# A change to a kernel

A Trainium2 kernel in raw Bass. Each change is traced through the code before it is run; then its result is given, and at the end why.

## The inputs

From the reference program:

~~~python
D_MODEL = 1024
BATCH = 1
SEQ = 512
DEPTH = 2
N_MIXERS = 2
N_A_LAYERS = (DEPTH + N_MIXERS - 1) // N_MIXERS
N_B_LAYERS = DEPTH // N_MIXERS
D_FF = 4 * D_MODEL
RMS_EPS = 1e-6
ROPE_THETA = 10000.0
N_MOD = 6
D_RNN = 1280
LRU_BLOCKS = 5
LRU_BLOCK = D_RNN // LRU_BLOCKS
CONV_WIDTH = 4
LRU_C = 8.0
N_HEADS = 16
HEAD_DIM = D_MODEL // N_HEADS
KV_DIM = HEAD_DIM
IDX_HEADS = 8
IDX_DIM = 64
TOPK_MAX = 256
Q_BLOCK = 128
B_WIDTHS = (N_HEADS * HEAD_DIM, KV_DIM, KV_DIM, IDX_HEADS * IDX_DIM, IDX_DIM, IDX_HEADS)
B_IN = sum(B_WIDTHS)
B_SPLITS = tuple(int(v) for v in np.cumsum(B_WIDTHS)[:-1])
GRID_W = 64
CTX_LEN = 256
NORM_EPS = 1e-6
GDN_HEADS = 8
GDN_DK = 64
GDN_DV = 64
GDN_CONV = 5
GDN_CHUNK = 64
GDN_QK_W = GDN_HEADS * GDN_DK
GDN_V_W = GDN_HEADS * GDN_DV
MLA_HEADS = 8
MLA_NOPE = 64
MLA_ROPE = 32
MLA_V = 64
MLA_Q_LORA = 256
MLA_KV_LORA = 128
NA_HEADS = 8
NA_DIM = 64
NA_WIN_H = 8
NA_WIN_W = 16
NA_W = NA_HEADS * NA_DIM
GQA_HEADS = 8
GQA_KV_HEADS = 2
def setup_inputs(seed=0):
    out = dict(first_inputs(seed))
    for name, value in second_inputs(seed + 1).items():
        if name != "x":
            out[name + "_2"] = value
    return out
def setup_inputs(seed=0):
    import zlib
    import numpy as np
    out = dict(_drawn_inputs(seed))
    spreads = {}
    factors = {'norm_mix_g': 3.137,
     'norm_ffn_g': 3.414,
     'a_conv_b': 3.861,
     'a_gate_r_b': 8.0,
     'a_gate_i_b': 8.0,
     'b_q_norm_g': 8.0,
     'b_k_norm_g': 8.0,
     'b_mod_2': 6.067,
     'g_pre_mix_2': 5.113,
     'g_post_mix_2': 7.026,
     'g_pre_ffn_2': 4.87,
     'g_post_ffn_2': 21.812,
     'gdn_a_log_2': 3.469,
     'gdn_out_norm_2': 8.0,
     'mla_q_norm_2': 8.0,
     'mla_w_q_up_2': 3.057,
     'mla_kv_norm_2': 8.0,
     'na_rpb_2': 64.0,
     'gqa_q_norm_2': 21.572,
     'gqa_k_norm_2': 8.0}
    for name, (base, spread) in spreads.items():
        noise = np.random.default_rng([zlib.crc32(name.encode()), seed]).standard_normal(out[name].shape)
        drawn = base * np.exp(spread * noise) if base else spread * noise
        out[name] = jnp.asarray(drawn.astype(out[name].dtype))
    for name, factor in factors.items():
        out[name] = (out[name] * factor).astype(out[name].dtype)
    return out
~~~

## The kernel

This version passes the check below. Parts that the changes do not touch are left out, as marked.

~~~python
from contextlib import ExitStack
import numpy as np
import concourse.bass as bass
from concourse import mybir
F32 = mybir.dt.float32
F32R = mybir.dt.float32r
ALU = mybir.AluOpType
ACT = mybir.ActivationFunctionType
AXX = mybir.AxisListType.X
S, C, ST = 512, 256, 768
NEG = -1.0e30
GONE = -3.0e38
PANEL = 32
NSLOT = 2
SBW = 53000
GROUP = 8
# ... lines 17 to 72 left out
CONSTS = {}
# ... lines 74 to 92 left out
    def rot(base, head, half, n=128):
# ... lines 94 to 113 left out
    col = p % 64
# ... lines 115 to 139 left out
    def up(self, *events):
        self.n += self.step
        for ev in events:
            self.when[ev] = self.n
        return self.sem, self.step
    def now(self):
        return self.sem, self.n
# ... lines 147 to 152 left out
    def at(self, *event):
        for s in self.all:
            if event in s.when:
                return s.sem, s.when[event]
        assert Stage.counting, (self.name, event)
        return self.pe.sem, 0
# ... lines 159 to 164 left out
    def wait_ge(self, sem, value):
        if value > self.had.get(id(sem), 0):
            self.e.wait_ge(sem, value)
            self.had[id(sem)] = value
# ... lines 169 to 171 left out
        self.mm, self.tr = e.matmul, e.transpose
# ... lines 173 to 179 left out
        self.tt, self.ts, self.cp, self.memset = e.tensor_tensor, e.tensor_scalar, e.tensor_copy, e.memset
# ... lines 181 to 183 left out
        self.stt, self.rec, self.red = e.scalar_tensor_tensor, e.reciprocal, e.tensor_reduce
        self.ttr, self.max8, self.replace8, self.scan = e.tensor_tensor_reduce, e.max, e.match_replace, e.tensor_tensor_scan
# ... lines 186 to 191 left out
def col(x, w=128):
    return slice(x * w, (x + 1) * w)
def par(y):
    return slice(64 * y, 64 * y + 64)
# ... lines 196 to 251 left out
    def done(self, name, k, m, n=1):
# ... lines 253 to 256 left out
    def __init__(self, st, jobs, alloc_tiles, d_ada, sems, early=()):
        self.st, self.jobs, self.d_ada, self.sems, self.early = st, jobs, d_ada, sems, early
# ... lines 259 to 282 left out
        _, conds, bias, MOD = self.jobs[j]
# ... lines 284 to 298 left out
def program(nc, d_w, d_ada, d_const, d_rope, d_par, d_cond, d_rpb, d_x, d_ctx, d_out):
    with ExitStack() as es:
        with nc.sbuf_tensor("SB", [128, SBW], F32) as SB:
            pass
        PSB = es.enter_context(nc.psum_tensor("PSB", [128, 8 * 512], F32))
        pos = [0]
        def sem(name):
            return es.enter_context(nc.semaphore(name))
# ... lines 307 to 311 left out
        def tiles(n, w):
            a = alloc(n * w)
            return [a[:, i * w:(i + 1) * w] for i in range(n)]
        cst, parm = alloc(NCONST), alloc(NPARAM)
        K = {n: cst[:, o:o + w] for n, (o, w) in CONSTS.items()}
        Pm = {n: parm[:, o:o + w] for n, (o, w) in PARAMS.items()}
        ident, ones = K["ident"], K["ones"]
        x0 = pos[0] = -(-pos[0] // 64) * 64
        X = tiles(8, S)
# ... lines 321 to 336 left out
        banks = [PSB[:, i * 512:(i + 1) * 512] for i in range(8)]
# ... lines 338 to 340 left out
        with ExitStack() as panel_groups:
            panel_groups.enter_context(nc.sbuf_tensor("below_panels", [128, w0], F32))
            WSR = [panel_groups.enter_context(nc.sbuf_tensor(f"WSR{j}", [128, GROUP * 128], F32R))
                   for j in range(NSLOT * PANEL // GROUP)]
        es.enter_context(nc.sbuf_tensor("kept", [128, arena0], F32))
# ... lines 346 to 368 left out
        def rounded_tiles(name, n, w, at=None):
# ... lines 370 to 373 left out
            with ExitStack() as below:
                if at > arena0:
                    below.enter_context(nc.sbuf_tensor(f"{name}_below", [128, at - arena0], F32))
                t = below.enter_context(nc.sbuf_tensor(name, [128, n * w], F32R))
            return [(t[:, i * w:(i + 1) * w].bitcast(F32), t[:, i * w:(i + 1) * w]) for i in range(n)]
        def stage(name, at=arena0):
# ... lines 380 to 399 left out
        def modulation(st, jobs, early=()):
            return Modulation(st, jobs, tiles, d_ada, ada_landed, early)
        def mod_jobs(i, cs, first=0, end=12):
            m = len(cs)
            MOD = MOD1[:, 48 * i:48 * i + 48] if i < 2 else MOD2[:, 96 * (i - 2):96 * (i - 2) + 96]
# ... lines 405 to 418 left out
        def linear(e, st, g0, ring, name, mts, nkt, xs, chunks, ready, m=128, each=None, free=0):
# ... lines 420 to 456 left out
            def act(self, e, A, j):
                if j < self.groups:
                    p, t, (hf, hr, lr) = self.group(j)
                    e.wait_ge(*W.landed(p))
                    if j >= len(self.bufs):
                        e.wait_ge(*self.st.at("group_used", j - len(self.bufs)))
                    e.act(hr, t, ACT.Copy).then_inc(*A.up(("hi", j)))
            def pool(self, e, G, j):
                if j < self.groups:
                    p, t, (hf, hr, lr) = self.group(j)
                    e.wait_ge(*W.landed(p))
                    e.wait_ge(*self.st.at("hi", j))
                    end = self.first + (j + 1) * GROUP
                    done = [("panel", p)] if end % PANEL == 0 or end >= self.first + len(self.of) else []
                    e.tt(lr, t, hf, ALU.subtract).then_inc(*G.up(("lo", j), *done))
# ... lines 472 to 483 left out
            def pool(self, e, G, j):
                if j < self.groups:
                    _, t, (hf, hr, lr) = self.group(j)
                    e.wait_ge(*self.st.at("hi", j))
                    e.tt(lr, t, hf, ALU.subtract).then_inc(*G.up(("lo", j)))
# ... lines 489 to 494 left out
        def linear3(e, st, g0, ring, sp, name, mts, ks, xs, chunks, ready, each=None, free=0):
# ... lines 496 to 541 left out
        def turn3(e, st, g0, ring, sp, name, mts, ks, xs, chunks, ready):
            for c, (lo, n) in enumerate(chunks):
                for x, k in enumerate(ks):
                    for w in ready(x, lo):
                        e.wait_ge(*w)
                    for i, mt in enumerate(mts):
# ... lines 548 to 558 left out
                        done = ([("mm", g)] if last else []) + (used if c == len(chunks) - 1 else [])
# ... lines 560 to 564 left out
        def inv_rms(e, A, r, lo, n, waits, key, count=1024.0):
# ... lines 566 to 578 left out
        def rglru(mod):
# ... lines 580 to 618 left out
            def pe(e):
# ... lines 620 to 633 left out
                for f, name in gates:
                    for k in range(2):
# ... lines 636 to 640 left out
                        done = [("mm", g)] if k else []
# ... lines 642 to 801 left out
        def add_square(v, D, st, acc, t, mt, lo=0, n=S):
# ... lines 803 to 827 left out
        def ffn1(i, mod):
# ... lines 829 to 837 left out
            first, second = [row(0)], [row(1), row(2)]
# ... lines 839 to 881 left out
            def act(e):
# ... lines 883 to 894 left out
                for q in quarters:
                    for mt in range(8):
# ... lines 897 to 903 left out
                        ps = banks[ring[g % 4]]
# ... lines 905 to 925 left out
            def dve(v):
# ... lines 927 to 940 left out
                for q in quarters:
                    for mt in range(8):
                        u = 8 * q + mt
                        ps = banks[ring[g % 4]]
# ... lines 945 to 960 left out
            def pool(e):
                for j in range(hv.groups):
                    hv.pool(e, G, j)
                    if j == 1:
                        after(e, st)
            return sp, pe, act, dve, pool
        class QueryParts:
            def __init__(self, st, n, nqb, queries, slots, ready):
                self.st, self.n, self.nqb, self.queries, self.slots, self.ready = st, n, nqb, queries, slots, ready
            def act(self, e, A, h):
                if h < self.n:
                    y = par(h % 2)
                    for w in self.ready(h):
                        e.wait_ge(*w)
                    if h >= 4:
                        e.wait_ge(*self.st.at("score", 2 * self.nqb * (h // 2 - 1) - 1))
                    e.act(self.slots(h)[0][1][y, :], self.queries(h)[y, :], ACT.Copy).then_inc(*A.up(("q_hi", h)))
            def dve(self, v, D, h):
                if h < self.n:
                    y, other = par(h % 2), par(1 - h % 2)
# ... lines 981 to 987 left out
        class Attention:
            def __init__(self, st, npairs, nqb, passes, V, nkeys, mask, out, q_ready, u0=0, parts=None, rest=None):
                self.st, self.npairs, self.nqb, self.passes, self.V, self.parts = st, npairs, nqb, passes, V, parts
                self.nkeys, self.mask, self.out, self.q_ready, self.rest = nkeys, mask, out, q_ready, rest
                self.u0 = u0
# ... lines 993 to 1015 stand in the diff
                for i, s, _, t, pair, _ in self.steps():
                    if hook:
# ... lines 1018 to 1025 stand in the diff
                            e.wait_ge(*wq)
                        for lo in range(0, nk, 512):
                            n = min(512, nk - lo)
                            steps = self.passes(h, b, lo, n)
                            for x, (q, k) in enumerate(steps):
                                e.mm(ps[:, lo:lo + n], q, k, x == 0, x == len(steps) - 1).then_inc(*P.up(("score", s)))
                    if t is not None:
                        nk = self.nkeys(self.items[t][2])
                        e.wait_ge(*st.at("p_scaled", t))
                        for lo in range(0, nk, 512):
                            n = min(512, nk - lo)
# ... lines 1037 to 1057 stand in the diff
                for i, s, _, t, _, done in self.steps():
                    if hook:
                        u = hook(i, u)
                    if done is not None:
                        p, b0, end = self.chunks[done]
# ... lines 1063 to 1097 stand in the diff
                for i, s, x, t, _, done in self.steps():
                    if hook:
                        u = hook(i, u)
                    if self.parts and s is not None and s % self.nqb == 2:
# ... lines 1102 to 1114 stand in the diff
                            v.red(mx, ps[:, 0:nk], AXX, ALU.max, negate=True).then_inc(*D.up(("neg_max", s)))
                        else:
# ... lines 1117 to 1151 stand in the diff
                self.SQ, self.RST = SQ, RST
                self.uses = [(i, c) for i in range(len(xs)) for c in range(len(chunks(i)))]
            def bank(self, i, c):
# ... lines 1155 to 1164 left out
            def pe(self, e, P, i):
                st, sq = self.st, self.SQ[i % len(self.SQ)]
                for c, (lo, n) in enumerate(self.chunks(i)):
# ... lines 1168 to 1171 left out
                    e.mm(b[:, 0:n], K["bd64"], sq[:, lo:lo + n]).then_inc(*P.up(("head_sum", i), ("head_sum", i, c)))
            def act(self, e, A, i):
                st, r = self.st, self.RST[i % len(self.RST)]
                if i >= len(self.RST):
                    e.wait_ge(*st.at("normed", i - len(self.RST)))
                for c, (lo, n) in enumerate(self.chunks(i)):
                    b, _ = self.bank(i, c)
                    e.wait_ge(*st.at("head_sum", i, c))
                    e.act(r[:, lo:lo + n], b[:, 0:n], ACT.Ln, scale=1.0 / self.count, bias=K["eps"]).then_inc(
                        *A.up(("head_ln", i, c)))
                    e.wait_ge(*A.now())
                    e.act(r[:, lo:lo + n], r[:, lo:lo + n], ACT.Exp, scale=-0.5).then_inc(*A.up(("head_rms", i, c)))
# ... lines 1184 to 1204 left out
            def act(self, e, A, i):
                st = self.st
                e.wait_ge(*st.at("turn", i))
                if i >= len(self.T):
                    e.wait_ge(*st.at("turned", i - len(self.T)))
                e.act(self.T[i % len(self.T)], self.b, ACT.Copy).then_inc(*A.up(("turn_sin", i)))
            def pool(self, e, G, i, copied=False):
                st, x = self.st, self.xs[i][:, 0:S]
                e.wait_ge(*st.at("turn", i))
                e.tt(x, x, self.cos, ALU.mult).then_inc(*G.up())
                e.wait_ge(*G.now())
                e.wait_ge(*st.at("turn_sin", i))
                if copied:
                    t = self.T[i % len(self.T)]
                    e.tt(t, t, self.sin, ALU.mult).then_inc(*G.up())
                    e.wait_ge(*G.now())
                e.tt(x, x, self.T[i % len(self.T)], ALU.add).then_inc(*G.up(("turned", i)))
# ... lines 1222 to 1229 left out
        def squares_act(e, A, st, mt, x, acc, SQ, lo=0, n=S):
# ... lines 1231 to 1233 left out
        def dsa(mod):
# ... lines 1235 to 1241 left out
            RP = tiles(2, S)
# ... lines 1243 to 1247 left out
            HQ, HR, RT = tiles(3, S), tiles(2, S), tiles(2, S)
            scratch = pos[0]
# ... lines 1250 to 1256 left out
            rot = Rotation(st, banks[7], RT, RP[0], RP[1], [dst[t] for t in order],
# ... lines 1258 to 1263 left out
            att = Attention(st, 8, 4,
# ... lines 1265 to 1278 left out
            def scores_pe(e, b):
                nk = 128 * (b + 1)
# ... lines 1281 to 1288 left out
            def pe(e):
# ... lines 1290 to 1320 left out
                def last_queries(i, u):
                    if i < 2:
                        hn.pe(e, P, 7 + i)
                    if i < 4:
                        rot.pe(e, P, 10 + i)
                    if i == 3:
                        e.wait_ge(*st.at("head_ln", 8, 0))
                    elif i == 4:
                        e.wait_ge(*st.at("turn_sin", 13))
                    return u
# ... lines 1331 to 1333 left out
            def act(e):
# ... lines 1335 to 1350 left out
                for s in range(9):
# ... lines 1352 to 1358 left out
                    if s < 3:
                        nk = 128 * (s + 2)
# ... lines 1361 to 1374 left out
                def last_queries(i, u):
                    if i < 2:
                        hn.act(e, A, 7 + i)
                    if i < 4:
                        rot.act(e, A, 10 + i)
                    if i == 8:
                        hv.act(e, A, 18)
                    return u
# ... lines 1383 to 1402 left out
            def dve(v):
# ... lines 1404 to 1413 left out
                for s in range(9):
                    if s >= 2:
                        hn.dve(v, D, s - 2)
                    if s < 3:
                        b, nk = s + 1, 128 * (s + 2)
# ... lines 1419 to 1435 left out
                def last_queries(i, u):
                    if 1 <= i < 3:
                        hn.dve(v, D, 6 + i)
                    return u
# ... lines 1440 to 1447 left out
            def pool(e):
# ... lines 1449 to 1456 left out
                rot.pool(e, G, 0)
                for y in range(2):
                    e.wait_ge(*st.at("turned", 0))
                    e.wait_ge(*G.now())
                    e.cp(KIZ[y][par(y), :], KI[par(y), :]).then_inc(*G.up(("index_key", y)))
# ... lines 1462 to 1464 left out
                for i in range(1, 4):
                    rot.pool(e, G, i)
                    hv.pool(e, G, i + 5)
                rot.pool(e, G, 4)
                for b in range(4):
                    e.wait_ge(*st.at("vw", b))
                    e.ts(VW[b][:, 64:72], VW[b][:, 64:72], 8.0 ** -0.5, None, ALU.mult).then_inc(*G.up(("vw_scaled", b)))
                for s in range(9):
                    if s == 3:
                        rot.pool(e, G, 5, True)
                        e.wait_ge(*st.at("turned", 5))
                        e.cp(KH_R, KK).then_inc(*G.up())
                        e.wait_ge(*G.now())
                        e.tt(KL_R, KK, KH, ALU.subtract).then_inc(*G.up(("key",)))
# ... lines 1479 to 1487 stand in the diff
        def pre2_dve(v, D, i, m, gname, s_sc, H, both, gl, gc):
            g = Pm[gname][:, 8 * i:8 * i + 8]
# ... lines 1490 to 1534 left out
            def act(self, e, A):
                st = self.st
                for lo, n, _, w in self.todo:
                    inv_rms(e, A, self.pbanks[w][:, 0:n], lo, n, [st.at("post_sum", w)], "post")
                if self.following:
                    for j in range(2):
                        ahead_act(e, self.following, j)
                if self.more:
                    for lo, n, xs, w in self.todo:
                        for f in range(8):
                            e.wait_ge(*st.at("added", w, f))
                            e.act(self.Y[f][:, lo:lo + n], xs[f], ACT.Square).then_inc(*A.up(("post_square", w, f)))
                        inv_rms(e, A, rx(lo, n), lo, n, [st.at("next_sum", w)], "next")
# ... lines 1548 to 1562 left out
            def pool(self, e, G):
                st = self.st
                for lo, n, xs, w in self.todo:
                    for f in (1, 3, 5, 7):
                        e.wait_ge(*st.at("post_scaled", w, f))
                        e.tt(xs[f], xs[f], self.Y[f][:, lo:lo + n], ALU.add).then_inc(*G.up(("added", w, f)))
        def even(m):
# ... lines 1570 to 1582 left out
            GG, z, z2, mx, spx, GL, ea = alloc(96), alloc(96), alloc(96), alloc(96), alloc(96), alloc(96), alloc(16)
# ... lines 1584 to 1631 left out
            def act(e):
# ... lines 1633 to 1635 left out
                for mt in range(20):
# ... lines 1637 to 1649 left out
                    for c, (lo, n) in enumerate(BOTH):
                        g = 2 * mt + c
                        ps = banks[ring[g % 6]][:, 0:n]
# ... lines 1653 to 1683 left out
            def dve(v):
# ... lines 1685 to 1688 left out
                for mt in range(16):
                    if 3 <= mt < 11:
                        hn.dve(v, D, mt - 3)
                    for c, (lo, n) in enumerate(BOTH):
                        g = 2 * mt + c
                        ps = banks[ring[g % 6]][:, 0:n]
# ... lines 1695 to 1729 left out
            def pool(e):
                after(e, st)
                for x, pd in enumerate(PADS):
                    for y, lo in enumerate((0, 514, 516, 774)):
                        e.memset(pd[:, lo:lo + 2], 0.0).then_inc(*G.up(("pad", 4 * x + y)))
            return (sp, pe, act, dve, pool), (QKV, GT, MIXb, RAW, AB, mark, spill_landed)
        gdn_front = {}
        def mla(QKV, GT, MIXb, RAW, AB, mark, spill_landed):
# ... lines 1738 to 1742 left out
            T, rq, rk = tiles(3, S), alloc(ST), alloc(ST)
            QK = [[(XREG[:, a:a + ST], XREG[:, a + ST:a + 2 * ST]) for a in (4 * ST * y, 4 * ST * y + 2 * ST)]
                  for y in range(2)]
            RT = tiles(2, S)
            att = Attention(st, 4, 6,
                            lambda h, b, l, n: [(QK[(h // 2) % 2][h % 2][0][0:96, col(b)],
                                                 QK[(h // 2) % 2][h % 2][1][0:96, (0 if b < 4 else S) + l:(0 if b < 4 else S) + l + n])],
                            lambda h, b, j: VT[(0 if b < 4 else 4) + j][:, h * 64:h * 64 + 64],
# ... lines 1751 to 1757 stand in the diff
                for h in range(8):
                    panels(e, "qup", 1, h)
                    panels(e, "kvk", 0, h)
                gdn_front["sp"](e)
            def project_pe(e, h, u):
                qh, kh = QK[h // 2 % 2][h % 2]
                for c in range(2):
                    if u + c >= 2:
                        e.wait_ge(*st.at("tbank", u + c - 2))
                for k in range(2):
                    t, landed = W.tile("qup", k, h)
                    e.wait_ge(*landed)
                    for c, (lo, n) in enumerate(BOTH):
                        done = [("transposed", u + c)] if k else []
                        e.mm(tb[(u + c) % 2][0:96, 0:n], t[:, 0:96], QD[k][:, lo:lo + n], k == 0, k == 1).then_inc(
                            *P.up(*done, *(W.done("qup", k, h) if c else [])))
# ... lines 1774 to 1776 left out
                for c, (lo, n) in enumerate(BOTH):
                    e.wait_ge(*st.at("tbank", u + c - 2))
                    e.mm(tb[(u + c) % 2][0:64, 0:n], t[:, 0:64], KVD[:, lo:lo + n]).then_inc(
                        *P.up(("transposed", u + c), *(W.done("kvk", 0, h) if c else [])))
                u += 2
                e.wait_ge(*st.at("tbank", u - 2))
                e.wait_ge(*st.at("q", h, 0))
                e.mm(tb[u % 2][0:96, 0:S], K["rot32"][0:96, 0:96], qh[0:96, 0:S]).then_inc(*P.up(("transposed", u), ("q_turn", h)))
# ... lines 1785 to 1802 left out
            def project_pool(e, h):
                q = QK[h // 2 % 2][h % 2][0][64:96, 0:S]
                e.wait_ge(*st.at("q_turn", h))
                e.tt(q, q, K["cosM"][64:96, :], ALU.mult).then_inc(*G.up())
                e.wait_ge(*G.now())
                e.wait_ge(*st.at("q_sin", h))
                e.tt(q, q, RT[h % 2][64:96, :], ALU.add).then_inc(*G.up(("q_turned", h)))
            def hooked(project, front):
                def hook(i, u):
                    p, r = divmod(i, 12)
                    front(i)
                    return project(2 * (p + 1) + r // 4 - 1, u) if p < 3 and r in (4, 8) else u
# ... lines 1815 to 1862 left out
            def dve(v):
# ... lines 1864 to 1880 left out
                att.dve(v, hooked(lambda h, x: project_dve(v, h, x), lambda i: gdn_front["dve"](v, i)))
            def pool(e):
# ... lines 1883 to 1887 left out
                e.tt(k, k, K["cosM"][64:96, :], ALU.mult).then_inc(*G.up())
# ... lines 1889 to 1892 left out
                for y in range(2):
                    for hh in range(2):
                        e.cp(QK[y][hh][1][64:96, :], KPE[64:96, :]).then_inc(*G.up(("k_pe", 2 * y + hh)))
                e.wait_ge(*G.now())
                for j in range(4):
                    x = QD[j % 2][:, 0:S] if j < 2 else QD[j % 2][:, S:ST]
# ... lines 1899 to 1907 stand in the diff
            P, A, D, G = st.all
            QT, KT, VT_ = QKV[0:4], QKV[4:8], QKV[8:12]
            O = [Ob[:, b * 512:(b + 1) * 512] for b in range(6)]
            KB, KB1, KZ, DEC = alloc(512), alloc(512), tiles(2, 512), alloc(1024)
            SS = tiles(2, 512)
            VB, KD, U, TQ = (tiles(2, 512) for _ in range(4))
            AT = tiles(2, 1024)
            Y = tiles(4, 512)
            BLK, INV = ([RX[par(d), i * 256:(i + 1) * 256] for d in range(2)] for i in range(2))
            OUTER = [RX[par(d), 512:576] for d in range(2)]
# ... lines 1918 to 1921 left out
            mst = stages[stages.index(st) - 1]
# ... lines 1923 to 1977 left out
            def chunk_of(tile_, c):
                first = qkv0 + tile_ * ST
# ... lines 1980 to 1998 left out
            def gates_in(e, n):
# ... lines 2000 to 2008 left out
                for y in range(2):
                    e.load(kb(n)[par(y), :], gate_rows[1, u, y * 512:(y + 1) * 512].partition_broadcast(64)).then_inc(beta_in[d], 16)
            def blocks_sp(e, n):
                d = n % 2
                e.wait_ge(*st.at("mt", n, 1))
                for b in range(8):
                    e.load(blocks[d, :, b].rearrange("m r c -> r m c"), g3(MTd[d])[col(b, 16), :, col(b, 16)]).then_inc(blocks_out[d], 16)
# ... lines 2016 to 2019 left out
            def inverse_sp(e, n):
# ... lines 2021 to 2025 left out
                for b in range(8):
                    e.load(g3(DTd[d])[col(b, 16), :, col(b, 16)], inverses[d, :, b].rearrange("m r c -> r m c")).then_inc(inverse_in[d], 16)
            def kk_pe(e, n, y):
                free(e, n, "kk", y)
                e.wait_ge(*st.at("key_beta", n))
                e.wait_ge(*st.at("key_rows", n, y))
                for x in range(4):
                    e.mm(bank(n, "kk", y)[:, col(x)], KZ[y][:, col(x)], kb(n)[:, col(x)]).then_inc(*P.up(("kk", n, y)))
            def front_pe(e, i):
                if i == 48:
                    for y in range(2):
                        e.wait_ge(*mst.at("score_read", 42 + y))
                        kk_pe(e, 0, y)
            def pe(e):
                e.wait_ge(later_landed, 16)
                def kk(n, y):
                    if n < 12:
                        kk_pe(e, n, y)
                def kq(n, y):
                    if n < 12:
                        d, c, cl, j0 = chunk(n)
                        free(e, n, "kq", y)
                        for x in range(4):
                            e.mm(bank(n, "kq", y)[:, col(x)], KZ[y][:, col(x)], QT[x][:, cl]).then_inc(*P.up(("kq", n, y)))
                def tokens(n, i):
                    if n < 12:
                        d, c, cl, j0 = chunk(n)
                        free(e, n, "tok", i)
                        for f in range(4):
                            e.tr(bank(n, "tok", i)[:, col(f)], (KT, VT_)[i][f][:, cl], ident).then_inc(*P.up(("tok_T", n, i)))
                def out(b):
                    free(e, "out", b)
                    e.wait_ge(*st.at("o_normed", b))
                    for f in range(4):
                        e.tr(bank("out", b)[:, col(f)], O[b][:, col(f)], ident).then_inc(*P.up(("o_T", b)))
# ... lines 2061 to 2159 left out
            def act(e):
# ... lines 2161 to 2182 left out
                for n in range(12):
# ... lines 2184 to 2206 left out
                    e.act(U[d], bank(n, "u"), ACT.Copy).then_inc(*A.up(("u", n), ("read", n, "u")))
# ... lines 2208 to 2214 left out
            def decay_arg_dve(v, n):
                d, c, cl, j0 = chunk(n)
                v.wait_ge(decay_in[d], 16 * (n // 2 + 1))
                v.tt(g3(dec(n)), g3(dec(n)), K[("negF", "negB")[d]].unsqueeze(1).broadcast_to([128, 8, 128]), ALU.add).then_inc(
# ... lines 2219 to 2226 left out
                    v.wait_ge(*st.at("md", n - 2, y, 6))
                v.tt(MT[2 * d + y], bank(n, "kk", y), dec(n)[:, y * 512:(y + 1) * 512], ALU.mult).then_inc(
                    *D.up(("mt", n, y), ("read", n, "kk", y)))
            def front_dve(v, i):
                if i in (40, 42):
                    decay_arg_dve(v, (i - 40) // 2)
                elif i == 50:
                    products_dve(v, 0, 0)
                    products_dve(v, 0, 1)
            def dve(v):
                v.wait_ge(later_landed, 16)
                def decay_arg(n):
                    if n < 12:
# ... lines 2240 to 2243 left out
                def scores(n, y):
                    if n < 12:
                        d = n % 2
                        v.wait_ge(*st.at("kq", n, y))
                        if n >= 2:
                            v.wait_ge(*st.at("o_sum", n - 2))
                        av = AT[d].rearrange("p (x two c) -> p x two c", two=2, c=128)[:, :, y, :]
                        v.tt(av, g3(bank(n, "kq", y)), g3(dec(n)[:, y * 512:(y + 1) * 512]), ALU.mult).then_inc(
                            *D.up(("at", n, y), ("read", n, "kq", y)))
# ... lines 2253 to 2356 left out
            def inverse_pool(e, n):
                if n < 12:
# ... lines 2359 to 2362 left out
                    if n == 0:
                        e.wait_ge(*mst.at("score", 47))
# ... lines 2365 to 2373 left out
                    for k in range(15, 0, -1) if d == 0 else range(15):
# ... lines 2375 to 2377 left out
                        e.wait_ge(*G.now())
                        e.tt(t, a3[:, r, k:k + 1].broadcast_to(shape), x3[:, k:k + 1, c].broadcast_to(shape), ALU.mult).then_inc(*G.up())
# ... lines 2380 to 2391 stand in the diff
                    if n < 12:
                        inverse_pool(e, n)
# ... lines 2394 to 2396 left out
                for n in range(12):
                    d, c, cl, j0 = chunk(n)
                    inverse(n + 1)
                    if n >= 2:
                        e.wait_ge(*st.at("past", n))
                        e.wait_ge(*st.at("vb", n))
                        e.tt(VB[d], VB[d], U[d], ALU.subtract).then_inc(*G.up(("rest", n)))
# ... lines 2404 to 2409 left out
        def even_out(m, QKV, MIXb, at, spill_landed):
# ... lines 2411 to 2413 left out
            Y = tiles(8, ST)
            acc, SQ = alloc(ST), tiles(2, S)
# ... lines 2416 to 2427 left out
            def act(e):
                after(e, st)
                for mt in range(8):
                    for c, (lo, n) in enumerate(BOTH):
                        g = 2 * mt + c
                        y = Y[mt][:, lo:lo + n]
                        e.wait_ge(*st.at("mm", g))
                        e.act(y, banks[ring[g % 6]][:, 0:n], ACT.Copy).then_inc(*A.up(("bank", g)))
                        e.wait_ge(*A.now())
                        squares2_act(e, A, st, mt, c, lo, n, y, acc, SQ)
                post.act(e, A)
# ... lines 2439 to 2445 left out
            def pool(e):
                after(e, st)
                e.wait_ge(spill_landed, 32)
                post.pool(e, G)
# ... lines 2450 to 2559 left out
            def pool(e):
                for j in range(hv.groups):
                    hv.pool(e, G, j)
                    if j == 1:
                        after(e, st)
                post.pool(e, G)
            return sp, pe, act, dve, pool
        def odd(m):
# ... lines 2568 to 2580 left out
            RP, GK = tiles(2, S), tiles(2, ST)
# ... lines 2582 to 2585 left out
            rot = Rotation(st, banks[7], tiles(2, S), RP[0], RP[1], xs, lambda i: st.at("normed", i))
# ... lines 2587 to 2590 left out
            first = {}
# ... lines 2592 to 2633 left out
            def act(e):
                after(e, st)
                pre2_act(e, A, st, m, 0, H, True)
                for g, (mt, c, lo, n) in enumerate(groups):
                    if c == 0 and mt >= 10:
                        hn.act(e, A, mt - 10)
                    ps = banks[ring[g % 6]][:, 0:n]
# ... lines 2641 to 2661 left out
            def dve(v):
# ... lines 2663 to 2666 left out
                for g, (mt, c, lo, n) in enumerate(groups):
                    if 4 <= mt < 8:
                        ps = banks[ring[g % 6]][:, 0:n]
# ... lines 2670 to 2702 left out
        def odd_attention(OUT, QP, parts, NKP, NV, GKP, GV, mark):
# ... lines 2704 to 2713 left out
            att = Attention(st, 8, 4, passes,
# ... lines 2715 to 2717 left out
                            lambda h, b: (512, TB[h % 4][:, (6 - 2 * b) * 64:(14 - 2 * b) * 64], [st.at("bias", h)]) if h < 8 else None,
# ... lines 2719 to 2727 left out
            def pe(e):
                after(e, st)
                att.pe(e)
            def act(e):
                after(e, st)
                att.act(e)
            def dve(v):
                after(v, st)
                att.dve(v)
            def pool(e):
                after(e, st)
                for y in range(2):
                    rows = par(1 - y)
                    e.ts(QP[2 * y + 5][1][rows, :].rearrange("p (x c) -> p x c", c=128),
# ... lines 2742 to 2751 stand in the diff
            P, A, D, G = st.all
            acc, SQ = alloc(S), tiles(2, S)
# ... lines 2754 to 2763 left out
            def act(e):
                after(e, st)
                for mt in range(8):
                    e.wait_ge(*st.at("mm", mt))
                    e.act(Y[mt], banks[ring[mt % 6]], ACT.Copy).then_inc(*A.up(("bank", mt)))
                    e.wait_ge(*A.now())
                    squares2_act(e, A, st, mt, 0, 0, S, Y[mt], acc, SQ)
                post.act(e, A)
# ... lines 2772 to 2776 left out
            def pool(e):
                after(e, st)
                post.pool(e, G)
            return sp, pe, act, dve, pool
        m2 = [[(part(MOD2[:, 96 * i:96 * i + 96], s, 2, 0), part(MOD2[:, 96 * i:96 * i + 96], s, 2, 1))
# ... lines 2782 to 2815 left out
        for st in stages:
# ... lines 2817 to 2839 left out
    up, kv = a["mla_w_q_up_2"][0], a["mla_w_kv_up_2"][0].reshape(128, 8, 128)
# ... lines 2841 to 2896 left out
        for col in range(64):
# ... lines 2898 to 2921 left out
~~~

## The check

Each version is built for the chip and then run in the instruction-level simulator with its race detector on. The run must end, and the outputs must be finite and agree with the reference within bounds. A version can fail by a data race, a semaphore race, a deadlock, NaN or inf, wrong values, a read of memory that it has not written, or a refusal by the build. The simulator fills memory that was never written with NaN and refuses most reads of bytes that still belong to an earlier tile.

## Change 1, to the kernel above

~~~diff
--- before.py
+++ after.py
@@ -993,23 +993,26 @@
                 self.items = [(p, hh, b) for p in range(npairs) for b in range(nqb) for hh in range(2)]
                 self.chunks = [(p, b0, min(nqb, b0 + 4)) for p in range(npairs) for b0 in range(0, nqb, 4)]
                 widest = max(nkeys(b) for b in range(nqb))
-                self.score_banks = [PSB[:, 0:1024], PSB[:, 1024:2048]] if widest > 512 else banks[0:4]
-                self.SB_, self.PT, self.ST_ = tiles(3, widest), tiles(4, widest), tiles(6, 8)
+                self.score_at = [0, 1024] if widest > 512 else [0, 512, 1024, 1536]
+                self.SB_, self.PT, self.ST_ = tiles(4, widest), tiles(3, widest), tiles(6, 8)
                 self.tbanks, self.obanks = banks[4:6], banks[6:8]
             def steps(self):
                 n = len(self.items)
-                for i in range(n + 4):
-                    pair = (i - 4) // 2 if i >= 4 and i % 2 == 0 and i - 4 < n else None
+                for i in range(n + 5):
+                    pair = (i - 5) // 2 if i >= 5 and i % 2 and i - 5 < n else None
                     done = None
-                    if i >= 5 and i % 2:
-                        p, _, b = self.items[i - 5]
+                    if i >= 6 and i % 2 == 0:
+                        p, _, b = self.items[i - 6]
                         done = next((k for k, (cp, _, end) in enumerate(self.chunks) if cp == p and end == b + 1), None)
-                    yield i, i if i < n else None, i - 1 if 1 <= i <= n else None, i - 2 if 2 <= i <= n + 1 else None, pair, done
+                    yield i, i if i < n else None, i - 1 if 1 <= i <= n else None, i - 3 if 3 <= i <= n + 2 else None, pair, done
+            def scores(self, s, nk):
+                at = self.score_at[s % len(self.score_at)]
+                return PSB[:, at:at + nk]
             def chunk_of(self, p, b):
                 return next(k for k, (cp, b0, end) in enumerate(self.chunks) if cp == p and b0 <= b < end)
             def scratch(self, i):
                 sc = self.ST_[i % 6]
-                return [sc[:, j:j + 1] for j in range(5)]
+                return [sc[:, j:j + 1] for j in range(4)]
             def pe(self, e, hook=None):
                 st, P = self.st, self.st.pe
                 u = self.u0
@@ -1018,8 +1021,8 @@
                         u = hook(i, u)
                     if s is not None:
                         p, hh, b = self.items[s]
-                        h, nk, ns = 2 * p + hh, self.nkeys(b), len(self.score_banks)
-                        ps = self.score_banks[s % ns]
+                        h, nk, ns = 2 * p + hh, self.nkeys(b), len(self.score_at)
+                        ps = self.scores(s, nk)
                         if s >= ns:
                             e.wait_ge(*st.at("score_read", s - ns))
                         for wq in self.q_ready(h):
@@ -1037,21 +1040,21 @@
                             if u >= 2:
                                 e.wait_ge(*st.at("tbank", u - 2))
                             for j in range(0, n, 128):
-                                e.tr(self.tbanks[u % 2][:, j:j + 128], self.SB_[t % 3][:, lo + j:lo + j + 128], ident).then_inc(
+                                e.tr(self.tbanks[u % 2][:, j:j + 128], self.SB_[t % 4][:, lo + j:lo + j + 128], ident).then_inc(
                                     *P.up(("transposed", u), ("p_read", t)))
                             u += 1
                     if pair is not None:
                         p, _, b = self.items[2 * pair]
                         k, nt = self.chunk_of(p, b), self.nkeys(b) // 128
-                        if k >= 2:
-                            e.wait_ge(*st.at("attended", k - 2))
+                        if k >= len(self.obanks):
+                            e.wait_ge(*st.at("attended", k - len(self.obanks)))
                         for hh in range(2):
                             e.wait_ge(*st.at("p_T", 2 * pair + hh))
                         at = (b - self.chunks[k][1]) * 128
                         for j in range(nt):
                             for hh in range(2):
-                                e.mm(self.obanks[k % 2][par(hh), at:at + 128], self.V(2 * p + hh, b, j),
-                                     self.PT[(2 * pair + hh) % 4][:, col(j)], j == 0, j == nt - 1).then_inc(*P.up(("value", pair)))
+                                e.mm(self.obanks[k % len(self.obanks)][par(hh), at:at + 128], self.V(2 * p + hh, b, j),
+                                     self.PT[(2 * pair + hh) % 3][:, col(j)], j == 0, j == nt - 1).then_inc(*P.up(("value", pair)))
             def act(self, e, hook=None):
                 st, A = self.st, self.st.act
                 u = self.u0
@@ -1063,35 +1066,32 @@
                         n = (end - b0) * 128
                         e.wait_ge(*st.at("value", (p * self.nqb + end) - 1))
                         ahead = [] if self.rest else [("attended", done)]
-                        e.act(self.out(p)[:, b0 * 128:b0 * 128 + n], self.obanks[done % 2][:, 0:n], ACT.Copy).then_inc(
+                        e.act(self.out(p)[:, b0 * 128:b0 * 128 + n], self.obanks[done % len(self.obanks)][:, 0:n], ACT.Copy).then_inc(
                             *A.up(("out_hi", done), *ahead))
                     if t is not None:
                         nk = self.nkeys(self.items[t][2])
                         for lo in range(0, nk, 512):
                             n = min(512, nk - lo)
                             e.wait_ge(*st.at("transposed", u))
-                            if t >= 4:
-                                e.wait_ge(*st.at("value", t // 2 - 2))
-                            e.act(self.PT[t % 4][:, lo:lo + n], self.tbanks[u % 2][:, 0:n], ACT.Copy).then_inc(*A.up(("tbank", u), ("p_T", t)))
+                            if t >= 3:
+                                e.wait_ge(*st.at("value", (t - 3) // 2))
+                            e.act(self.PT[t % 3][:, lo:lo + n], self.tbanks[u % 2][:, 0:n], ACT.Copy).then_inc(*A.up(("tbank", u), ("p_T", t)))
                             u += 1
                     if self.parts and s is not None and s % self.nqb == 0:
                         self.parts.act(e, A, s // self.nqb + 2)
                     if s is not None:
                         p, hh, b = self.items[s]
-                        h, nk, ps = 2 * p + hh, self.nkeys(b), self.score_banks[s % len(self.score_banks)]
-                        mx, m2, s1, s2, rc = self.scratch(s)
-                        pb = self.SB_[s % 3]
+                        h, nk, ps = 2 * p + hh, self.nkeys(b), self.scores(s, self.nkeys(b))
+                        mx, m2, s1, rc = self.scratch(s)
+                        pb = self.SB_[s % 4]
                         n = self.mask(h, b)
                         e.wait_ge(*st.at("neg_max", s))
-                        if s >= 3:
-                            e.wait_ge(*st.at("p_read", s - 3))
+                        if s >= 4:
+                            e.wait_ge(*st.at("p_read", s - 4))
                         if n is None:
                             e.act(pb[:, 0:nk], ps[:, 0:nk], ACT.Exp, bias=mx, accum_out=s1).then_inc(*A.up(("exp", s), ("score_read", s)))
                         else:
-                            n = n[0]
-                            e.act(pb[:, 0:n], pb[:, 0:n], ACT.Exp, bias=mx, accum_out=s1).then_inc(*A.up(("exp", s)))
-                            if n < nk:
-                                e.act(pb[:, n:nk], ps[:, n:nk], ACT.Exp, bias=mx, accum_out=s2).then_inc(*A.up(("exp", s), ("score_read", s)))
+                            e.act(pb[:, 0:nk], pb[:, 0:nk], ACT.Exp, bias=mx, accum_out=s1).then_inc(*A.up(("exp", s)))
             def dve(self, v, hook=None):
                 st, D = self.st, self.st.dve
                 u = self.u0
@@ -1102,13 +1102,13 @@
                         self.parts.dve(v, D, s // self.nqb + 2)
                     if s is not None:
                         p, hh, b = self.items[s]
-                        h, nk, ps = 2 * p + hh, self.nkeys(b), self.score_banks[s % len(self.score_banks)]
-                        mx, m2, s1, s2, rc = self.scratch(s)
-                        pb = self.SB_[s % 3]
+                        h, nk, ps = 2 * p + hh, self.nkeys(b), self.scores(s, self.nkeys(b))
+                        mx, m2, s1, rc = self.scratch(s)
+                        pb = self.SB_[s % 4]
                         n = self.mask(h, b)
                         v.wait_ge(*st.at("score", s))
-                        if s >= 3:
-                            v.wait_ge(*st.at("p_read", s - 3))
+                        if s >= 4:
+                            v.wait_ge(*st.at("p_read", s - 4))
                         if s >= 6:
                             v.wait_ge(*st.at("p_scaled", s - 6))
                         if n is None:
@@ -1117,35 +1117,37 @@
                             n, mask, ready = n
                             first = -3.0e38
                             if n < nk:
-                                v.red(m2, ps[:, n:nk], AXX, ALU.max).then_inc(*D.up())
+                                zero = K["negF"][:, 127:128].broadcast_to([128, nk - n])
+                                v.ttr(pb[:, n:nk], ps[:, n:nk], zero, 1.0, first, ALU.add, ALU.max, m2).then_inc(*D.up())
                                 v.wait_ge(*D.now())
                                 first = m2
                             for r in ready:
                                 v.wait_ge(*r)
                             v.ttr(pb[:, 0:n], ps[:, 0:n], mask, 1.0, first, ALU.add, ALU.max, mx).then_inc(
-                                *D.up(*([("score_read", s)] if n == nk else [])))
+                                *D.up(("score_read", s)))
                             v.wait_ge(*D.now())
                             v.ts(mx, mx, -1.0, None, ALU.mult).then_inc(*D.up(("neg_max", s)))
                     if done is not None and self.rest:
                         p, b0, end = self.chunks[done]
                         n = (end - b0) * 128
                         v.wait_ge(*st.at("out_hi", done))
-                        v.tt(self.rest(p)[:, b0 * 128:b0 * 128 + n], self.obanks[done % 2][:, 0:n],
+                        v.tt(self.rest(p)[:, b0 * 128:b0 * 128 + n], self.obanks[done % len(self.obanks)][:, 0:n],
                              self.out(p)[:, b0 * 128:b0 * 128 + n], ALU.subtract).then_inc(*D.up(("attended", done)))
                     if x is not None:
-                        p, hh, b = self.items[x]
-                        nk, masked = self.nkeys(b), self.mask(2 * p + hh, b)
-                        mx, m2, s1, s2, rc = self.scratch(x)
+                        mx, m2, s1, rc = self.scratch(x)
                         v.wait_ge(*st.at("exp", x))
-                        if masked is not None and masked[0] < nk:
-                            v.tt(s1, s1, s2, ALU.add).then_inc(*D.up())
-                            v.wait_ge(*D.now())
-                        v.rec(rc, s1).then_inc(*D.up())
-                        v.wait_ge(*D.now())
-                        pb = self.SB_[x % 3]
-                        v.ts(pb[:, 0:nk], pb[:, 0:nk], rc, None, ALU.mult).then_inc(*D.up(("p_scaled", x)))
+                        v.rec(rc, s1).then_inc(*D.up(("reciprocal", x)))
                     if t is not None:
                         u += len(range(0, self.nkeys(self.items[t][2]), 512))
+            def pool(self, e, hook=None):
+                st, G = self.st, self.st.pool
+                for i, _, x, _, _, _ in self.steps():
+                    if hook:
+                        hook(i)
+                    if x is not None:
+                        pb, nk = self.SB_[x % 4], self.nkeys(self.items[x][2])
+                        e.wait_ge(*st.at("reciprocal", x))
+                        e.ts(pb[:, 0:nk], pb[:, 0:nk], self.scratch(x)[3], None, ALU.mult).then_inc(*G.up(("p_scaled", x)))
         class HeadNorm:
             def __init__(self, st, chunks, hbanks, count, gain, xs, SQ, RST):
                 self.st, self.chunks, self.hbanks, self.count, self.gain, self.xs = st, chunks, hbanks, count, gain, xs
@@ -1479,9 +1481,12 @@
                     if s >= 5:
                         rot.pool(e, G, s + 1, True)
                     hv.pool(e, G, s + 9)
-                for i in range(10, 14):
-                    rot.pool(e, G, i, True)
-                hv.pool(e, G, 18)
+                def last_queries(i):
+                    if i < 4:
+                        rot.pool(e, G, 10 + i, True)
+                    if i == 9:
+                        hv.pool(e, G, 18)
+                att.pool(e, last_queries)
                 for j in range(19, 23):
                     hv.pool(e, G, j)
             return sp, pe, act, dve, pool
@@ -1751,7 +1756,7 @@
                             lambda b: ST if b < 4 else C, lambda h, b: None,
                             lambda p: OUT[p], lambda h: [st.at("q", h, 1), st.at("k", h, 1), st.at("q_turned", h), st.at("k_pe", 3)],
                             u0=10)
-            tb = banks[4:6]
+            tb = att.tbanks
             def sp(e):
                 after(e, st)
                 panels(e, "kvv", 0, 0)
@@ -1899,9 +1904,18 @@
                     e.wait_ge(*st.at("q_scaled", j))
                     e.ts(x, x, 96.0 ** -0.5, None, ALU.mult).then_inc(*G.up(("q_normed", j)))
                 e.wait_ge(*G.now())
-                for h in range(8):
+                for h in range(2):
                     project_pool(e, h)
-                gdn_front["pool"](e)
+                def later_heads(i):
+                    p, r = divmod(i, 12)
+                    if p < 3 and r in (4, 8):
+                        e.wait_ge(*G.now())
+                        project_pool(e, 2 * (p + 1) + r // 4 - 1)
+                        e.wait_ge(*G.now())
+                    gdn_front["pool"](e, i)
+                att.pool(e, later_heads)
+                e.wait_ge(*G.now())
+                gdn_front["pool"](e, 53)
             return sp, pe, act, dve, pool
         def gdn(QKV, qkv0, GT, Ob, at):
             st = stage("gdn", at)
@@ -2380,12 +2394,14 @@
                         e.wait_ge(*G.now())
                         e.tt(x3[:, r, c], x3[:, r, c], t, ALU.subtract).then_inc(*G.up(("inverse", n)))
                     e.wait_ge(*G.now())
-            def front_pool(e):
-                e.wait_ge(*mst.at("q_turn", 7))
-                e.wait_ge(*mst.at("q_turned", 7))
-                for y in range(2):
-                    e.memset(KZ[y], 0.0).then_inc(*G.up(("key_zeros", y)))
-                inverse_pool(e, 0)
+            def front_pool(e, i):
+                if i == 36:
+                    e.wait_ge(*mst.at("q_turn", 7))
+                    e.wait_ge(*mst.at("q_turned", 7))
+                    for y in range(2):
+                        e.memset(KZ[y], 0.0).then_inc(*G.up(("key_zeros", y)))
+                elif i == 53:
+                    inverse_pool(e, 0)
             gdn_front.update(sp=front_sp, pe=front_pe, act=front_act, dve=front_dve, pool=front_pool)
             def pool(e):
                 def inverse(n):
@@ -2742,10 +2758,17 @@
                          ones[rows, :].unsqueeze(1).broadcast_to([64, 4, 128]), 0.0, None, ALU.mult).then_inc(
                         *G.up(("rests_zero", y)))
                     e.wait_ge(*G.now())
-                for h in range(8):
+                def bias(h):
                     t3 = TB[h % 4].rearrange("p (e k) -> p e k", k=64)
                     e.wait_ge(rpb_landed[h % 4], 16 * (h // 4 + 1))
                     e.tt(t3, t3, K["namask"].unsqueeze(1).broadcast_to([128, 14, 64]), ALU.add).then_inc(*G.up(("bias", h)))
+                def later_heads(i):
+                    if i in (4, 6):
+                        bias(i // 2)
+                    if i in (12, 14, 20, 22):
+                        bias(4 + 2 * (i // 20) + i % 4 // 2)
+                bias(0), bias(1)
+                att.pool(e, later_heads)
             return sp, pe, act, dve, pool
         def odd_out(m, OUT, Y, mark):
             st = stage("o_out", mark)
~~~

### Trace

**Step 1. Hunks in order.**
- H1: `SB_` goes from 3 to 4 tiles and `PT` from 4 to 3. Scores are addressed by `score_at`, transposes lag 3, values lag 5, drains lag 6, and scratch has 4 columns.
- H2: PE takes its score view from `scores(s, nk)`.
- H3: PE uses `SB_[t % 4]` and `PT[.. % 3]`.
- H4: ACT uses `PT[t % 3]` and waits `value (t - 3) // 2`; it does one exp over `pb[:, 0:nk]` for a masked item, with reuse wait `p_read s-4`.
- H5: DVE waits `p_read s-4`.
- H6: DVE writes the unmasked tail through `ttr` with a `negF` column, puts `score_read` on the second `ttr`, and ends with `reciprocal`. A new `Attention.pool` scales `pb` and raises `p_scaled`.
- H7: dsa pool moves `rot` 10..13 and `hv` 18 into hooks.
- H8: `tb = att.tbanks`.
- H9: mla pool does heads 0,1 first, 2..7 by hook, then gdn front.
- H10: `front_pool` splits at 36 and 53.
- H11: odd attention pool does `bias` 0,1 first, 2..7 by hook.

**Step 2. Schedule ends.** For mla n=48, i runs 0..52. The last transpose is t=47 at i=50, pair 23 (items 46,47) at i=51, and the drain at i=52 reads `items[46]`, b=5, chunk end 6. For n=64, t=63 is at 66, pair 31 at 67, drain at 68, the last trip. First trips: t=0 at 3, pair 0 at 5, needing `p_T` 0 and 1 from ACT steps 3 and 4. No item is lost.

**Step 3. Does three-slot PT wait on the right value?** t=3 reuses item 0's slot and waits value 0; t=4 reuses item 1's, (4-3)//2=0; t=5 reuses item 2's and waits value 1. For t=2k+3, value k is issued at PE step 2k+5 and ACT copies at 2k+6. That value needs `p_T` 2k+1, from ACT step 2k+4. No cycle. The last trip, t=47, waits value 22, at PE step 49, before ACT step 50.

**Step 4. SB_ reuse.** Item s overwrites item s-4's slot. Both writers, the masked `ttr` on DVE and the unmasked exp on ACT, follow `p_read s-4`, issued at PE step s-1. `p_read` follows the PE wait on `p_scaled`, so Pool is finished too.

**Step 5. Cycle through four engines.** At step i, PE writes score i (needs `score_read` i-2 at tightest), then transposes i-3 (needs `p_scaled` i-3, Pool step i-2). Pool step i-2 needs `reciprocal` i-3 from DVE step i-2, which needs exp i-3 from ACT step i-3. DVE step i waits `p_read` i-4 and `p_scaled` i-6. ACT step i copies t=i-3, after PE step i, then waits `neg_max` i, whose score precedes that transpose. With i=20: PE score 20 uses `score_read` 18, transpose 17 uses Pool step 18. Every edge points to earlier work. The two-bank `tbank u-2` wait for 768-wide items also works, since ACT drains each half as it appears.

**Step 6. Scratch.** The unpacking is `mx, m2, s1, rc`, so Pool's `[3]` is `rc`. Six slots: DVE waits `p_scaled s-6` before writing `mx`; ACT writes `s1` only after `neg_max s`. The reciprocal of x+6 comes later on DVE than that wait, so Pool's read of `rc` is protected. Pool reads `pb` after `reciprocal`, which itself follows `exp`; the chain orders ACT's write too.

**Step 7. Masked tail.** In odd attention n=512, nk=768. Previously exp read PSUM for 512:768; now `pb[:, n:nk]` is written by the first `ttr`, so the whole-width exp reads written data. `D.now` stands between it and the second `ttr`, which reads `m2` and carries `score_read`; both PSUM reads are thus complete before PE reuses the bank. Each `ttr` has one PSUM tensor input, as the Trainium skill's PSUM page requires for VectorE.

**Step 8. Is `negF[:, 127]` zero?** Its table is left out. The printed use fixes the orientation: `mm(bank kk, KZ.., kb..)` and `mm(bank kq, KZ.., QT..)` put keys on partitions and queries on columns, and `dec` multiplies both. The forward solve runs k from 15 down, the order for rows above the diagonal, so allowed entries have partition ≤ column. Column 127 then allows every partition, and the mask there adds 0. A strict mask would spoil partition 127 only, but `at` needs its diagonal for a query's own key. Inferred rather than printed, yet consistent.

**Step 9. Pool operands.** The scaling is SBUF in, SBUF out, with a `[128,1]` scalar. GPSIMD touches no PSUM. Consumers on PE wait on its completion semaphore. Port sharing with VectorE costs time only.

**Step 10. dsa hooks.** Pool hook 0 waits turn 10, from PE hook 0. ACT's rot 12 at hook 2 needs `turned` 10, Pool hook 0. Rot 13 at hook 3 needs only PE hook 3, ahead of the first `p_scaled` wait in that step. Pair 4 first wants `turned` 10 when parts handle head 8 at s=24. `hv` 18 at Pool step 9 follows ACT's at step 8. Values begin at 5, after the existing `turn_sin` wait at 4, so banks[7] is free.

**Step 11. dsa memory.** Total size is unchanged, but `SB_[3]` now lies where `PT[0]` lay, and its first writer may be DVE at s=3. By then DVE has waited exp 1, so earlier ACT work is past, and score 3, so earlier PE work is past. The overlaid tiles in lines 1250 to 1278 are left out and cannot be settled.

**Step 12. mla hooks.** i=4,8 give heads 2,3; 16,20 give 4,5; 28,32 give 6,7, matching the printed `hooked`. PE's projection precedes its step's other work, so Pool's `q_turn` wait at 4 is met. Head 2 is scored from item 12, after Pool step 4. `G.now` separates projections from scaling. The `u` counters move alike on PE, ACT and DVE, as all share t=i-3.

**Step 13. gdn front.** KZ memset at 36 follows `q_turned` 7 from step 32. Could a consumer of `key_zeros` be earlier? Pool hook 36 needs exp 34, so only a wait by ACT at hook 34 or before would lock. `front_act` is left out; printed fronts are at 40, 42, 48, 50. The kk banks rest on `score_read` 42 and 43, and later items are 256 wide, leaving banks 1 and 3 untouched. The inverse at 53 runs after Pool's last scaling at 48 and after DVE's 50, so it holds back nobody. MT's placement is also left out; DVE at 50 has seen exp 47.

**Step 14. Bias.** i=4,6 give 2,3; 12,14 give 4,5; 20,22 give 4+2+0=6 and 7. Heads 4 and 5 are first needed at item 32/2=16, heads 6 and 7 at item 24. TB[0] is last used by item 6 and TB[2] by item 14, well before hooks 12 and 20, so the reload can land. The loader's own wait is left out.

**Step 15. Weighing.** No printed line shows a fault. The riskiest new access is Pool's in-place scaling of `SB_[x % 4]`, closed by `e.wait_ge(*st.at("reciprocal", x))` before it and `p_scaled` waits after it. Residual doubt lies in the unseen `negF` table, `front_act` and the dsa overlay. The forecast is that the version passes.

Verdict before the run: it passes the check (chance of passing: 80 in 100).

### Result

The version passed the check. It also gave the right result on a Trainium2 chip.

## Why change 1 passed

A near version failed with a data race:

~~~text
PsumBankConflict: PSUM bank conflict (core 0): PE WRITE(PSB) and the earlier Activation READ(PSB) both use PSUM bank 1, partitions 0-31, and nothing orders them: the earlier instruction is Activation instruction #872 and engine PE is only synchronized with Activation instructions through #871.
Prior Instruction I-2570 : ACT Activation wait:S[mla_dve]>=10 out=[dt.float32@SB_set+46272:[[53000, 128], [1, 768]], dt.float32@SB_set+51650:[[53000, 128], [1, 1]]] in=[dt.float32@PSB_set:[[4096, 128], [1, 768]], dt.float32@SB_set+51648:[[53000, 128], [1, 1]], 1, 0] func=ActivationFunctionType.Exp  update:S[mla_act]++1
[cut]
~~~

From that version to this one (the hunks that bear on the fault; 4 others are left out):

~~~diff
--- before.py
+++ after.py
@@ -994,7 +994,7 @@
                 self.chunks = [(p, b0, min(nqb, b0 + 4)) for p in range(npairs) for b0 in range(0, nqb, 4)]
                 widest = max(nkeys(b) for b in range(nqb))
-                self.score_at = [0, 768, 1536] if widest > 512 else [0, 512, 1024, 1536]
+                self.score_at = [0, 1024] if widest > 512 else [0, 512, 1024, 1536]
                 self.SB_, self.PT, self.ST_ = tiles(4, widest), tiles(3, widest), tiles(6, 8)
-                self.tbanks, self.obanks = (banks[5:7], banks[7:8]) if widest > 512 else (banks[4:6], banks[6:8])
+                self.tbanks, self.obanks = banks[4:6], banks[6:8]
             def steps(self):
                 n = len(self.items)
@@ -1009,8 +1009,4 @@
                 at = self.score_at[s % len(self.score_at)]
                 return PSB[:, at:at + nk]
-            def pieces(self, s, nk):
-                at = self.score_at[s % len(self.score_at)]
-                cuts = [0] + [x for x in range(-at % 512, nk, 512) if x] + [nk]
-                return [(lo, end - lo) for lo, end in zip(cuts, cuts[1:])]
             def chunk_of(self, p, b):
                 return next(k for k, (cp, b0, end) in enumerate(self.chunks) if cp == p and b0 <= b < end)
@@ -1032,5 +1028,6 @@
                         for wq in self.q_ready(h):
                             e.wait_ge(*wq)
-                        for lo, n in self.pieces(s, nk):
+                        for lo in range(0, nk, 512):
+                            n = min(512, nk - lo)
                             steps = self.passes(h, b, lo, n)
                             for x, (q, k) in enumerate(steps):
~~~

Two score slots alternate, and a slot may be refilled only after `e.wait_ge(*st.at("score_read", s - ns))`. That wait protects columns, so it is sufficient only if no two slots share a PSUM bank. The line that ensures this is `self.score_at = [0, 1024] if widest > 512 else [0, 512, 1024, 1536]`. At width 768 the slots are columns 0 to 767 (banks 0, 1) and 1024 to 1791 (banks 2, 3). Transposes stay in `banks[4:6]`, values in `banks[6:8]`.

The near version used `[0, 768, 1536]`. Slot 0 ended inside bank 1 and slot 1 began at column 768 of the same bank. Its PE waited only for the read three items back, so nothing ordered score s+1, writing bank 1, after the Exp of item s, still reading columns 512 to 767. The message fits: a 768-wide Exp reading `PSB` from its start, a PE write in bank 1, and PE synchronized one Activation instruction short. It does not name the PE instruction, so the next slot's score matmul is likely. Its `pieces` split matmuls at bank edges but did not order the engines.

The deciding rule is the PSUM page's: two engines must be kept apart by bank and quadrant, even at disjoint columns. The message applies the same rule.

The trace in hindsight. The forecast was right. Steps 3 to 5 decided it by closing slot reuse and the four-engine cycle. No step worked out the banks of the two 768-wide score slots, the riskiest layout point; step 13 touched it only for the last narrow items.

Step 13 is false in "only a wait by ACT at hook 34 or before would lock". `reciprocal` 34 is issued in DVE step 35, after its hook, so a DVE wait for `key_zeros` at hook 35 or before would lock too. So would a PE one at hook 35 or before, since DVE step 35 waits for `score` 35 before it issues that reciprocal.

Step 10 is incomplete in "Rot 13 at hook 3 needs only PE hook 3": ACT's copy there also waits for `turned` 11, from Pool hook 1. That wait is met, so the step's conclusion stands.

Step 8's zero column was inferred. The dsa overlay, `front_act`, the kk bank map and the odd key width rested on left-out lines. The pass settles them for this simulator run, and the right chip result supports them.

To carry over. When PSUM slots are resized or their count changes, turn each slot's column range into banks and check that a wait orders every pair of engines sharing a bank and quadrant, not only reuse of the same columns.
